# A change to a kernel

A Trainium2 kernel in raw Bass. Each change is traced through the code before it is run; then its result is given, and at the end why.

## The inputs

From the reference program:

~~~python
D_MODEL = 1024
BATCH = 1
SEQ = 2048
DEPTH = 2
DEC_BATCH = 8
DEC_SEQ = 1
PAST_LEN = 4096
PAGE_SIZE = 128
HEAD_DIM = 64
GROUP_W = D_MODEL // 4
CONV_W = GROUP_W
CONV_K = 3
RWKV_W = GROUP_W
RWKV_HEADS = RWKV_W // HEAD_DIM
LORA_W = 64
LORA_A = 64
RWKV_SHIFT_W = 3 * RWKV_W + LORA_W + LORA_A
MLA_HEADS = GROUP_W // HEAD_DIM
Q_RANK = 256
KV_RANK = 128
NOPE_DIM = 64
ROPE_DIM = 32
V_DIM = HEAD_DIM
MLA_W = MLA_HEADS * V_DIM
N_MEM = 256
MEM_HEADS = 4
MEM_W = MEM_HEADS * HEAD_DIM
D_MIX = CONV_W + RWKV_W + MLA_W + MEM_W
IN_SPLITS = (CONV_W, CONV_W, CONV_W, CONV_W, RWKV_SHIFT_W, RWKV_W, Q_RANK, KV_RANK, ROPE_DIM, MLA_W, MEM_W, MEM_W)
D_IN = 4 * CONV_W + RWKV_SHIFT_W + RWKV_W + Q_RANK + KV_RANK + ROPE_DIM + MLA_W + 2 * MEM_W
RWKV_SPLITS = (RWKV_W, RWKV_W, RWKV_W, LORA_W, LORA_A)
Q_BLOCK = 128
RMS_EPS = 1e-6
LNX_EPS = 64e-5
ROPE_BASE = 10000.0
DECAY_SCALE = 0.6065306597
MLA_SCALE = (NOPE_DIM + ROPE_DIM) ** -0.5
NEG_INF = -1e30
~~~

The reference program's inputs, by name, type and shape:

~~~text
x_prompt: float32 [1, 2048, 1024]
x_sample: float32 [8, 1, 1024]
cache_ckv: float32 [2, 320, 128, 128]
cache_krope: float32 [2, 320, 128, 32]
cache_mem_k: float32 [2, 8, 256, 4, 64]
cache_mem_v: float32 [2, 8, 256, 4, 64]
state_conv: float32 [2, 8, 2, 256]
state_rwkv_shift: float32 [2, 8, 896]
state_rwkv: float32 [2, 8, 4, 64, 64]
page_table: int32 [8, 32]
mem_prompt: float32 [1, 256, 1024]
pre_norm_g: float32 [2, 1024]
post_norm_g: float32 [2, 1024]
w_in: float32 [2, 1024, 3360]
w_out: float32 [2, 1024, 1024]
conv_w: float32 [2, 3, 256]
rwkv_mu: float32 [2, 896]
rwkv_w0: float32 [2, 256]
rwkv_w2: float32 [2, 64, 256]
rwkv_a0: float32 [2, 256]
rwkv_a2: float32 [2, 64, 256]
rwkv_k_k: float32 [2, 256]
rwkv_k_a: float32 [2, 256]
rwkv_r_k: float32 [2, 4, 64]
rwkv_lnx_g: float32 [2, 256]
rwkv_lnx_b: float32 [2, 256]
mla_q_norm_g: float32 [2, 256]
mla_w_uq: float32 [2, 256, 384]
mla_kv_norm_g: float32 [2, 128]
mla_w_uk: float32 [2, 128, 4, 64]
mla_w_uv: float32 [2, 128, 4, 64]
mem_norm_g: float32 [2, 1024]
w_mem_k: float32 [2, 1024, 256]
w_mem_v: float32 [2, 1024, 256]
~~~

## The kernel

This version passes the check below. Parts that the changes do not touch are left out, as marked.

~~~python
from contextlib import ExitStack
import concourse.bass as bass
import numpy as np
from concourse import mybir
F32 = mybir.dt.float32
BF16 = mybir.dt.bfloat16
I32 = mybir.dt.int32
ALU = mybir.AluOpType
ACT = mybir.ActivationFunctionType
AX = mybir.AxisListType.X
MULT, ADD, SUB, POW, MAX, MIN = ALU.mult, ALU.add, ALU.subtract, ALU.pow, ALU.max, ALU.min
P = 128
D = 1024
KD = D // P
L = 2
S = 2048
NS = 8
T = 256
NB = S // T
# ... lines 20 to 22 left out
NH = 4
PAST, PAGE, NPHYS = 4096, 128, 320
NPG = PAST // PAGE
R, RD, NOPE = 128, 32, 64
# ... lines 27 to 34 left out
GROUPS = [("wlal", 1792, 128), ("k", 1280, 256), ("r", 1024, 256), ("v", 1536, 256), ("ckv", 2432, 192),
          ("qd", 2176, 256), ("mq", 2848, 256), ("cx", 512, 256), ("cc", 256, 256), ("cb", 0, 256),
          ("cg", 768, 256), ("rg", 1920, 256), ("ag", 2592, 256), ("mg", 3104, 256)]
NG = len(GROUPS)
TILES = [(g, i, 128 * i, min(128, w - 128 * i)) for g, (_, _, w) in enumerate(GROUPS) for i in range((w + 127) // 128)]
NTILES = len(TILES)
BY_ACT = {"wlal", "k", "r", "v", "ckv", "qd", "mq", "cx"}
ACT_TILES = [t for t, x in enumerate(TILES) if GROUPS[x[0]][0] in BY_ACT]
LAST = [max(t for t, x in enumerate(TILES) if x[0] == g) for g in range(NG)]
DVE_TILES = [t for t, x in enumerate(TILES) if GROUPS[x[0]][0] not in BY_ACT]
OUT_ORDER = [0, 1, 4, 5, 6, 7, 2, 3]
PAIRS = [t for t, x in enumerate(TILES) if t < 17 and x[1] == 0 and GROUPS[x[0]][2] == 256]
NPAIR = len(PAIRS)
# ... lines 48 to 66 left out
def loads_of_slot(g):
    return 16 * sum(2 if GROUPS[q][1] == 0 else 1 for q in range(g % 2, g + 1, 2))
# ... lines 69 to 96 left out
class Block:
    def __init__(self, l, block, m=None, e=None):
        self.m, self.e = m, e
        self.l, self.block, self.prompt = l, block, block is not None
        self.px = l * IT + block + 1 if self.prompt else l * IT
        self.ot = l * IT + (block if self.prompt else NB)
        if self.prompt:
            self.it, self.ip, self.tok, self.n, self.tiles = l * NB + block, l * NB + block, block * T, T, 2
        else:
            self.n, self.tiles = NS, 1
        self.ns = NS if block == 0 else 0
        self.unit = l * NS + block - 1 if block else None
        self.steps = 0
        self.turns = self.prompt and block + 1 < NB
        self.last = self.prompt and block + 1 == NB
        self.bank = 0 if self.last else 4
        self.fast = bool(block)
        self.fp = l * (NB - 1) + block - 1 if self.fast else None
class Sig:
    def __init__(self, ctx, nc, name, n, base=0):
        self.h, self.n, self.base = ctx.enter_context(nc.semaphore(name)), n, base
    def at(self, it, k):
        return it * self.n + (k + self.base)
def build_program(nc, a):
    ctx = ExitStack()
    with ctx:
        def sb(name, shape, dt=F32):
            return ctx.enter_context(nc.sbuf_tensor(name, shape, dt))
        begun = []
        def sig(name, n, base=0):
            s = Sig(ctx, nc, name, n, base)
            if base:
                begun.append(s)
# ... lines 130 to 138 stand in the diff
        pr = sb("pr", [P, 7, T + 1])
        halo = sb("halo", [P, 7])
# ... lines 141 to 156 left out
        postg = sb("postg", [P, D])
        cs = sb("cs", [NOPE + RD, 2, T])
        xin = sb("xin", [P, 2, D])
# ... lines 160 to 185 left out
        PP = [ctx.enter_context(nc.psum_tensor(f"bank{i}", [P, 512], F32)) for i in range(8)]
        tsum = wout[:, :, :].rearrange("p a (b k t) -> p (a b) k t", b=2, k=KD // 2)
# ... lines 188 to 214 left out
        PTe = [[whole(t) for t in (T1, T2, T3, eP)],
               [pr[:, 2 * i:2 * i + 2, 1:1 + T].rearrange("p a (b q) -> p a b q", b=2) for i in range(3)] + [whole(Ls)]]
# ... lines 217 to 219 left out
        shn = Q96f[0:NS, 0:896]
        cvn = qr[0:2 * NS, 0, :]
# ... lines 222 to 228 stand in the diff
        pieces = [Gf[:, 0:1024], Gf[:, 1024:2048], KRf, Sm[:, :, :].rearrange("p a k -> p (a k)")]
        krg = OO[:, :, :].rearrange("p a t -> p (a t)")
# ... lines 231 to 238 left out
        woutq = [wout[:, 0, :], wout[:, 1, :], flat4(PT), flat4(XX)]
        woutd = [wout[:, 0, :], wout[:, 1, :]] + [winf[:, i * D:(i + 1) * D] for i in range(4)] \
            + [kv[:, 6144 + i * D:6144 + (i + 1) * D] for i in range(2)]
# ... lines 242 to 245 left out
        def small(o, k, rows=slice(0, P)):
            return kv[rows, 7680 + o:7680 + o + k * NS].rearrange("p (k b) -> p k b", b=NS)
# ... lines 248 to 257 left out
        def K(name, n=None, m=P):
            w = dict(CONSTS)[name] if n is None else n
# ... lines 260 to 265 left out
        mgram = K("mgram").rearrange("p (a q) -> p a q", a=3)
        mlev = K("mlev").rearrange("p (a q) -> p a q", a=6)
# ... lines 268 to 274 stand in the diff
        s_mw = sig("memory_weights_loaded", 32)
        s_vt = sig("vectors_transposed", 1)
# ... lines 277 to 279 left out
        s_mem = {n: sig("mem_" + n, c, int(n == "out")) for n, c in dict(ss=2, xn=2, tp=2, hT=1, kv=2, kvr=1, kt=1, out=64, pw=2, pr=2).items()}
# ... lines 281 to 294 left out
        s_wi = [sig(f"w_in_loaded{i}", loads_of_slot(NG - 2 + i)) for i in range(2)]
        s_pj = sig("projected", NTILES, base=1)
        s_pa = sig("projection_read", NTILES)
# ... lines 298 to 304 stand in the diff
        s_sac = sig("sample_scalar_steps_done", max(SAC.values()))
        s_spo = sig("sample_roots_done", 3)
        s_sbk = sig("sample_banks_read", 5)
        s_scs = sig("sample_rope_loaded", 48)
# ... lines 309 to 317 stand in the diff
        s_sqd = sig("squares_summed", 3)
        s_bor = sig("bonus_read", 1)
# ... lines 320 to 324 left out
        s_kc = sig("rotary_columns_copied", 1)
# ... lines 326 to 374 left out
        s_wou = sig("w_out_used", KD, base=1)
# ... lines 376 to 401 left out
        s_dxe = sig("decode_exponentials", 1)
# ... lines 403 to 409 stand in the diff
        def sample_rows(l):
            return xres[l, S:S + NS, :] if l else a["x_sample"][:, 0, :]
        blk = ctx.enter_context(nc.Block())
        def prompt_loop(eng, body, l):
            for m in range(NB // 2):
                for e in range(2):
                    body(Block(l, m * 2 + e, m, e), m, e)
# ... lines 417 to 435 left out
        def _(sp):
            for s in begun:
                sp.sem_inc(s.h, 1)
            sp.dma_start(cst[:, :], a["cst"]).then_inc(s_const.h, 16)
            sp.dma_start(fmask[:, :], a["fm"]).then_inc(s_const.h, 16)
            sp.wait_ge(s_const.h, 32)
            def memory_loads(l):
                sl = bass.ds(l, 1)
                sp.wait_ge(s_pj.h, s_pj.at(l * NB, 0))
                sp.dma_start(memx, a["mem_prompt"][0].rearrange("(t p) d -> p t d", p=P)).then_inc(s_mtl.h, 16)
                def rows(name, src):
                    n = dict(VECS)[name]
                    sp.dma_start(vecrow[VOFF[name]:VOFF[name] + n, :], src.rearrange("a (n p) -> (a n) p", p=P)).then_inc(s_lvl.h, 16)
                sp.wait_ge(s_vr.h, s_vr.at(l, 0))
                rows("pre", a["pre_norm_g"][sl, :])
                rows("conv", a["conv_w"][sl].rearrange("a k c -> a (k c)"))
                rows("mu", a["rwkv_mu"][sl, :])
                rows("w0", a["rwkv_w0"][sl, :])
                rows("a0", a["rwkv_a0"][sl, :])
                rows("kk", a["rwkv_k_k"][sl, :])
                rows("ka", a["rwkv_k_a"][sl, :])
                rows("rk", a["rwkv_r_k"][sl].rearrange("a h d -> a (h d)"))
                rows("lg", a["rwkv_lnx_g"][sl, :])
                rows("lb", a["rwkv_lnx_b"][sl, :])
                rows("qn", a["mla_q_norm_g"][sl, :])
                rows("kn", a["mla_kv_norm_g"][sl, :])
                rows("mn", a["mem_norm_g"][sl, :])
                wm = kv[:, 0:4096].rearrange("p (k n) -> p k n", k=KD)
# ... lines 464 to 469 left out
            for l in range(L):
                sl = bass.ds(l, 1)
                count = [0]
                def put(dst, src):
                    sp.dma_start(dst, src).then_inc(s_lw.h, 16)
# ... lines 475 to 478 left out
                def load_x(px, tok):
                    sp.wait_ge(s_xn.h, s_xn.at(px, 0))
                    if px == l * IT + 2:
                        sp.sem_inc(s_x.h, 16)
# ... lines 483 to 489 stand in the diff
                for p in (0, RD, NOPE):
                    sp.dma_start(scs[p:p + RD, :, :], csd[:, :, S:S + NS].rearrange("c p t -> p c t")).then_inc(s_scs.h, 16)
                put(postg[:, :], a["post_norm_g"][sl, :].broadcast_to([P, D]))
# ... lines 493 to 502 left out
                def block(B):
                    rope_rows(B)
                    for g in range(2 if B.block else 0, NG):
# ... lines 506 to 517 stand in the diff
                    for p in (0, NOPE):
                        sp.dma_start(cs[p:p + RD, :, 0:n], csd[:, :, bass.ds(tok, n)].rearrange("c p t -> p c t")).then_inc(s_cs.h, 16)
                def store_rows(ot, tok):
                    sp.wait_ge(s_of.h, s_of.at(ot, 1))
                    o = xres[l + 1:l + 2, bass.ds(tok, T), :].rearrange("a (t p) d -> p (a t) d", p=P)
                    sp.dma_start(o, xin[:, :, :]).then_inc(s_od.h, 16)
                def memory_rows(u, it):
                    sp.wait_ge(s_lvr.h, s_lvr.at(it, 1))
                    b = u % NS
                    sp.dma_start(dmk[:, :, :], a["cache_mem_k"][sl, b].rearrange("a (t p) h d -> p (a t) (h d)", p=P)).then_inc(s_dml.h, 16)
# ... lines 528 to 533 stand in the diff
                        sp.wait_ge(s_pj.h, s_pj.at(ip, LAST[g - 2] + 1))
# ... lines 535 to 541 stand in the diff
                        sp.wait_ge(s_wou.h, s_wou.at(it, 0))
                    elif i < 4 and last:
                        sp.wait_ge(s_pj.h, s_pj.at(ip, 25))
# ... lines 545 to 552 left out
                def prompt_block(B, m, e):
                    block(B)
                    if B.block + 1 < NB:
# ... lines 556 to 558 left out
                    if B.block + 1 < NB:
# ... lines 560 to 562 left out
                    if B.turns:
# ... lines 564 to 566 left out
                    sp.dma_start(xin[:, :, :], prompt_rows(l, B.tok)).then_inc(s_xl.h, 16)
                    for i in range(6, KD):
# ... lines 569 to 595 left out
                B = Block(l, None)
                if l + 1 < L:
# ... lines 598 to 606 left out
                sp.dma_start(xin[0:NS, 0, :], sample_rows(l)).then_inc(s_xl.h, 16)
            sp.wait_ge(s_od.h, L * IT * s_od.n + 1)
            sp.wait_ge(s_state.h, L * s_state.n + 1)
            sp.wait_ge(s_sts.h, L * s_sts.n)
            sp.wait_ge(s_co.h, L * NB * s_co.n + 1)
            sp.wait_ge(s_sco.h, L * s_sco.n)
            sp.wait_ge(s_mem["out"].h, L * s_mem["out"].n + 1)
        @blk.tensor
        def _(pe):
            def mm(out, lhsT, rhs, start=True, stop=True):
                return pe.matmul(out, lhsT, rhs, start=start, stop=stop, skip_group_check=True)
# ... lines 618 to 622 left out
            def turn_memory(l):
                for j in range(2):
                    pe.wait_ge(s_mem["xn"].h, s_mem["xn"].at(l, j + 1))
                    for dt in range(KD):
# ... lines 627 to 629 left out
            def turn_x(px, j, k=1, bank=6):
# ... lines 631 to 633 left out
                for dt in range(KD):
# ... lines 635 to 638 left out
            def tile(B, t, k0=0, k1=KD):
                g, i, c, f = TILES[t]
                bank = tile_bank(t)
                if k0 == 0:
                    if i == 0:
                        pe.wait_ge(s_wi[g % 2].h, s_wi[g % 2].at(B.ip, loads_of_slot(g)))
                    if f == 64:
                        pe.wait_ge(s_kc.h, s_kc.at(B.ip, 1))
                    if B.fast and t in (7, 8):
                        pe.wait_ge(s_pp.h, s_pp.at(B.fp, 2))
                    elif B.fast and t in (17, 18):
                        pe.wait_ge(s_pp.h, s_pp.at(B.fp, NPAIR))
# ... lines 651 to 661 left out
                        pe.wait_ge(s_pa.h, s_pa.at(B.ip, t - 1))
                if f == 64:
# ... lines 664 to 688 stand in the diff
                elif i in (2, 3, 5):
                    pe.wait_ge(s_pp.h, s_pp.at(B.fp, {2: 1, 3: 3, 5: 4}[i]))
                elif i == 4:
# ... lines 692 to 711 stand in the diff
                    pe.wait_ge(s_sbk.h, s_sbk.at(B.l, B.block))
                if B.fast:
# ... lines 714 to 737 left out
            def rest(B, n):
# ... lines 739 to 773 left out
                    else:
                        tile(B, 19 + (s - 34) // 8, (s - 34) % 8, (s - 34) % 8 + 1)
# ... lines 776 to 782 stand in the diff
                                  pr[r0:r0 + 64, 6, 1:1 + B.n])
                last.then_inc(s_lo.h, 1)
# ... lines 785 to 794 left out
            def rwkv_chunks(B):
                ip = B.ip
                if B.fast:
                    pe.wait_ge(s_pp.h, s_pp.at(B.fp, 6))
# ... lines 799 to 802 left out
                def natural(j):
# ... lines 804 to 806 left out
                    for p in range(2):
                        for i, src in enumerate((pr[:, 4 + p, 1 + j * P:1 + (j + 1) * P], Kt[:, p, j * P:(j + 1) * P],
                                                 Bp[:, p, j * P:(j + 1) * P])):
                            tr(PP[4 + p][:, i * P:(i + 1) * P], src, P)
# ... lines 811 to 822 left out
                def grams(j):
                    for p in range(2):
                        for col, src in ((0, Bp), (P, Kt)):
                            for c in range(2):
                                for h in range(2):
                                    last = mm(PP[2 * j + h][half(c), p * T + col:p * T + col + P], src[half(h), p, tok(j, c)],
# ... lines 829 to 1222 left out
            pe.wait_ge(s_const.h, 32)
            for l in range(L):
# ... lines 1225 to 1228 left out
                pe.wait_ge(s_mem["hT"].h, s_mem["hT"].at(l, 1))
# ... lines 1230 to 1282 left out
        def _(v):
# ... lines 1284 to 1294 left out
            def normalise_memory(l):
                for j in range(2):
                    v.wait_ge(s_mem["ss"].h, s_mem["ss"].at(l, j + 1))
                    last = v.tensor_scalar(st[:, 4 + j:5 + j], st[:, j:j + 1], 1.0 / D, EPS, MULT, ADD)
                    inverse_roots(s_mem["pw"], s_mem["pr"], last, l, j + 1)
# ... lines 1300 to 1302 left out
            def take_memory(l):
# ... lines 1304 to 1306 left out
                last.then_inc(s_mem["hT"].h, 1)
            def seen_tiles(B, k):
                v.wait_ge(s_pa.h, s_pa.at(B.ip, k))
            def token_sums(B):
                h = [[hT[:, a * 4:(a + 1) * 4, j * P:(j + 1) * P] for j in range(2)] for a in range(2)]
                v.wait_ge(s_hT.h, s_hT.at(B.px + 1, 2))
                v.wait_ge(s_wou.h, s_wou.at(B.ot, 6))
                v.tensor_tensor(tsum[:, 0], h[0][1], h[0][0], SUB)
                v.tensor_tensor(tsum[:, 2], h[1][1], h[0][1], SUB)
                drain()
                v.tensor_tensor(tsum[:, 1], h[1][1], tsum[:, 0], SUB)
                drain()
                v.tensor_tensor(tsum[:, 3], h[1][0], tsum[:, 1], SUB).then_inc(s_tc.h, 1)
            def take_pair(B, i, dst):
                t = PAIRS[i]
                X, Y = (PP[tile_bank(t + a)][:, :].rearrange("p (q t) -> p q t", q=4) for a in range(2))
                v.wait_ge(s_p1.h, s_p1.at(B.fp, i + 1))
                v.tensor_tensor(dst[:, 0, :].rearrange("p (a t) -> p a t", a=2), X[:, 1:3, :],
                                first[i % 2].unsqueeze(1).broadcast_to([P, 2, P]), ADD)
                drain()
                v.wait_ge(s_pj.h, s_pj.at(B.ip, t + 2))
                v.tensor_tensor(partial, Y[:, 0:2, :], dst[:, 0, P:T].unsqueeze(1).broadcast_to([P, 2, P]), ADD)
                drain()
                v.tensor_tensor(dst[:, 0, P:T], Y[:, 2, :], partial[:, 0, :], ADD)
                v.tensor_tensor(dst[:, 1, 0:P], Y[:, 3, :], partial[:, 1, :], ADD)
                v.tensor_tensor(dst[:, 1, P:T], Y[:, 0, :], partial[:, 1, :], ADD).then_inc(s_pp.h, 1)
                drain()
            def shift(B, a0, a1, seen):
                n = B.n
                if B.fast and a1 - a0 == 2:
                    take_pair(B, seen // 2 - 1, pr[:, a0:a1, 1:1 + n])
                else:
                    seen_tiles(B, seen)
                cur = pr[:, a0:a1, 1:1 + n]
                d = T3[:, 0:a1 - a0, 0:n]
                v.tensor_copy(halo[:, a0:a1], pr[:, a0:a1, n:n + 1].rearrange("p a o -> p (a o)"))
                v.tensor_tensor(d, pr[:, a0:a1, 0:n], cur, SUB)
# ... lines 1344 to 1347 left out
                v.tensor_copy(pr[:, a0:a1, 0:1], halo[:, a0:a1].unsqueeze(2)).then_inc(s_shift.h, 1)
                drain()
            def rwkv_prepare(B):
                it, n = B.it, B.n
                kx, rx, vx = (pr[:, i:i + 2, 1:1 + n] for i in (2, 0, 4))
# ... lines 1353 to 1362 left out
                    decode_memory_scores(B.unit)
                shift(B, 4, 6, 7)
# ... lines 1365 to 1371 stand in the diff
                for p in range(2):
                    v.tensor_tensor_scan(Ls[:, p, :], K("scan"), sw[:, p, :], 0.0, MULT, ADD)
                drain()
                v.tensor_tensor(T3[:, :, :], Ls[:, :, :], sw[:, :, :], SUB).then_inc(s_sg.h, 1)
                if B.fast:
# ... lines 1377 to 1393 left out
                if B.fast:
# ... lines 1395 to 1416 left out
                if B.fast:
# ... lines 1418 to 1426 left out
            def bonus(B):
                n = B.n
                v.wait_ge(s_sqd.h, s_sqd.at(B.it, 3))
                v.tensor_tensor(bon[:, :, 0:n], halves(3, n), pr[:, 4:6, 1:1 + n], MULT).then_inc(s_bor.h, 1)
# ... lines 1431 to 1437 left out
            def convolution_input(B):
                if not B.fast:
# ... lines 1440 to 1474 left out
            def rwkv_chunks(B):
# ... lines 1476 to 1480 left out
                for j in range(2):
# ... lines 1482 to 1496 left out
                    for c in range(2):
                        Q, X = slice(64 * c, 64 * c + 64), slice(64 - 64 * c, 128 - 64 * c)
# ... lines 1499 to 1501 left out
                    v.tensor_tensor(xi, K("id64").unsqueeze(1).broadcast_to([P, 2 * NH, 64]), xi, SUB).then_inc(s_grr.h, 1)
# ... lines 1503 to 1506 left out
                for lev in range(5):
# ... lines 1508 to 1514 left out
                    for j in range(2):
# ... lines 1516 to 1521 left out
                        v.tensor_tensor(XI[j][:, 0, 2:4, :], XI[j][:, 0, 2:4, :], d, SUB).then_inc(s_xxr.h, 1)
                    drain()
                for j in range(2):
                    for c in range(2):
                        Q = slice(64 * c, 64 * c + 64)
# ... lines 1527 to 1648 left out
            def sample_latents(B):
# ... lines 1650 to 1679 left out
                src = PP[1][:, 0:32].rearrange("p (h b) -> p b h", h=NH)
# ... lines 1681 to 1746 left out
            def sample_states(l, steps):
# ... lines 1748 to 1750 left out
                for i in steps:
                    spread(l, i)
                    v.wait_ge(s_spe.h, s_spe.at(l, SPE["spread"] + i))
                    for q in range(2):
                        rows = PP[q][:, :].rearrange("p (a j) -> p a j", j=64)
# ... lines 1756 to 1821 left out
            def decode_shift(n):
# ... lines 1823 to 1830 left out
                v.tensor_tensor(sd[:, 40:48].rearrange("p (t h) -> p t h", t=2), sd[:, 64:72].rearrange("p (t h) -> p t h", t=2),
                                PP[7][:, 404:408].unsqueeze(1).broadcast_to([P, 2, NH]), SUB).then_inc(s_dm2.h, 1)
# ... lines 1833 to 1846 left out
            def sample_memory(l):
                v.reciprocal(msum[:, :, :, :].rearrange("p b a h -> p (b a h)"), msum[:, :, :, :].rearrange("p b a h -> p (b a h)"))
                drain()
                for h in range(2):
                    H = slice(64 * h, 64 * h + 64)
# ... lines 1852 to 1865 left out
            v.wait_ge(s_const.h, 32)
# ... lines 1867 to 1946 left out
        def _(act):
            ctx.enter_context(nc.allow_non_contiguous_dma(reason="rows of small states"))
            act.wait_ge(s_const.h, 32)
            for l in range(L):
                sl, sn = bass.ds(l, 1), bass.ds(l + 1, 1)
                def memory_squares(l):
                    act.wait_ge(s_mtl.h, s_mtl.at(l, 16))
                    for j in range(2):
                        act.activation(junk[:, j * D:(j + 1) * D], memx[:, j, :], ACT.Square, accum_out=st[:, j:j + 1]).then_inc(s_mem["ss"].h, 1)
# ... lines 1956 to 1965 left out
                def sum_squares(px, tiles=2, out=flat3(OO)):
# ... lines 1967 to 1970 left out
                    for j in range(tiles):
                        if j:
                            act.drain()
                        act.activation(out[:, 0:D], rows_of(px)[:, j, :], ACT.Square, accum_out=st[:, j:j + 1]).then_inc(s_ss.h, 2 // tiles)
# ... lines 1975 to 1980 left out
                def take_h(px, j, cols, k=1, bank=6):
                    act.wait_ge(s_xt.h, s_xt.at(px, j + k))
                    w = cols.stop - cols.start
                    for dt in range(KD):
                        last = act.mul(hT[:, dt, cols], PP[bank + dt // 4][:, (dt % 4) * P:(dt % 4) * P + w], V("pre", dt))
# ... lines 1986 to 1988 left out
                def take_tile(B, t, o):
                    f = TILES[t][3]
                    bank = tile_bank(t)
                    act.wait_ge(s_pj.h, s_pj.at(B.ip, t + 1))
                    if f == 64:
                        if B.ns:
# ... lines 1995 to 2001 left out
                    if B.ns:
                        act.activation(sproj[0:f, t, :], PP[bank][0:f, T:T + NS], ACT.Copy)
                    tiles = {7: 7, 17: 9}.get(t, 1) if B.fast else 1
                    act.activation(o, PP[bank][0:o.shape[0], 0:T], ACT.Copy).then_inc(s_pa.h, tiles)
                def copy_first(B, i):
                    act.wait_ge(s_px.h, s_px.at(B.fp, i + 1))
                    if i >= 2:
                        act.wait_ge(s_pp.h, s_pp.at(B.fp, i - 1))
                    act.activation(first[i % 2], PP[tile_bank(PAIRS[i])][:, 0:P], ACT.Copy).then_inc(s_p1.h, 1)
                def begin(B):
                    it, n, w = B.it, B.n, min(B.n, P)
                    dst = {"wlal": pr[:, 6:7], "k": pr[:, 2:4], "r": pr[:, 0:2], "v": pr[:, 4:6], "qd": qd,
                           "mq": mq, "cx": cxs}
                    def take(name):
                        for t, (g, i, c, f) in enumerate(TILES):
                            if GROUPS[g][0] != name:
                                continue
                            if B.fast and t in PAIRS:
                                copy_first(B, PAIRS.index(t))
# ... lines 2021 to 2032 left out
                    def halves(bank, m, parts=P):
# ... lines 2034 to 2040 stand in the diff
                    take("k")
# ... lines 2042 to 2047 left out
                    for p in range(2):
                        act.activation(sw[:, p, 0:n], halves(4, n)[:, p, :], ACT.Tanh, bias=nvec[:, p:p + 1], scale=0.5)
                        last = act.activation(aa[:, p, 0:n], halves(5, n)[:, p, :], ACT.Tanh, bias=nvec[:, 2 + p:3 + p], scale=0.5)
                    last.then_inc(s_lor.h, 1)
# ... lines 2052 to 2106 left out
                def finish(B):
                    it, w = B.ot, min(B.n, P)
                    act.wait_ge(s_wou.h, s_wou.at(it, KD))
# ... lines 2110 to 2114 left out
                    if not B.prompt:
                        act.wait_ge(s_of.h, s_of.at(it, 1))
                        act.dma_start(xres[sn, S:S + NS, :].rearrange("a p d -> p (a d)"), xin[0:NS, 0, :]).then_inc(s_od.h, 16)
# ... lines 2118 to 2122 left out
                def block(B, m, e):
# ... lines 2124 to 2134 left out
                    def queries(i):
                        act.wait_ge(s_qp.h, s_qp.at(B.it, i + 1))
                        H = slice(2 * i, 2 * i + 2)
# ... lines 2138 to 2140 left out
                        act.activation(Q96[NOPE:NOPE + RD, H, :], x[NOPE + RD:P], ACT.Copy).then_inc(s_qpr.h, 1)
# ... lines 2142 to 2153 left out
                    def gate(x, g):
                        act.drain()
                        act.activation(g[:, :, :], x, ACT.Tanh, scale=0.5).then_inc(s_ge.h, 1)
# ... lines 2157 to 2176 left out
                    for out, src in ((a["ckv"], ckvN), (a["krope"], kro[:, :, :])):
                        act.dma_start(out[sl, bass.ds(B.tok, T), :].rearrange("a (t p) c -> p (a t) c", p=P), src).then_inc(s_co.h, 16)
# ... lines 2179 to 2252 left out
                    if B.turns:
# ... lines 2254 to 2271 left out
                def sample_gates():
                    act.wait_ge(s_sdv.h, s_sdv.at(l, SDV["shifted"]))
                    act.activation(sge, sproj[:, 19:27, :], ACT.Tanh, scale=0.5)
                    act.activation(spr[0:64, 6, :], spr[0:64, 6, :], ACT.Tanh).then_inc(s_sac.h, 1)
                    act.wait_ge(s_spe.h, s_spe.at(l, SPE["lora"]))
                    for p in range(2):
                        c = slice(p * NS, (p + 1) * NS)
                        act.activation(ssw[:, p, :], PP[0][:, c], ACT.Tanh, bias=nvec[:, p:p + 1], scale=0.5)
                        last = act.activation(saa[:, p, :], PP[1][:, c], ACT.Tanh, bias=nvec[:, 2 + p:3 + p], scale=0.5)
# ... lines 2281 to 2284 left out
                act.mul(nvec[:, 0:2], V("w0", 0, 2), 0.5)
                act.mul(nvec[:, 2:4], V("a0", 0, 2), 0.5)
# ... lines 2287 to 2293 stand in the diff
                sum_squares(px + 1, 2, junk)
                act.wait_ge(s_xt.h, s_xt.at(px, 2))
# ... lines 2296 to 2304 left out
                if l + 1 < L:
                    memory_squares(l + 1)
                finish(Block(l, None))
        @blk.gpsimd
        def _(pool):
# ... lines 2310 to 2312 left out
            pool.wait_ge(s_const.h, 32)
# ... lines 2314 to 2327 left out
            def x_roots(px, tiles=2):
                k = 2 // tiles
                for j in range(tiles):
# ... lines 2331 to 2333 left out
                    pool.tensor_scalar(st[:, 4 + j:5 + j], st[:, 4 + j:5 + j], 1.0 / D, EPS, MULT, ADD)
# ... lines 2335 to 2340 left out
            for l in range(L):
                def memory_roots(l):
                    for j in range(2):
                        root(s_mem["pw"], s_mem["pr"], l, j + 1, st[:, 4 + j:5 + j])
# ... lines 2345 to 2354 left out
                def gather(b, q):
                    dst, cache, g = (pieces[q], "cache_ckv", 16) if q < 4 else (krg, "cache_krope", 4)
# ... lines 2357 to 2384 stand in the diff
                        x_roots(B.px + 1)
                    pool.wait_ge(s_y.h, s_y.at(B.ip, 4))
                    for q in range(3):
                        gather(B.block, q)
# ... lines 2389 to 2396 stand in the diff
                        pool.tensor_tensor(sinv, sinv, mhalf[:, :].unsqueeze(2).broadcast_to([P, 2, NS]), POW).then_inc(s_spo.h, 1)
                    out_roots(B)
                prompt_loop(lambda: pool, block, l)
                if l + 1 < L:
                    memory_roots(l + 1)
                out_roots(Block(l, None))
    return nc
_OUTS = [("xres", (L + 1, S + T, D)), ("ckv", (L, S + NS, R)), ("krope", (L, S + NS, RD)),
         ("mem_k", (L, NM, 256)), ("mem_v", (L, NM, 256)), ("conv_p", (L, 2, 256)), ("conv_s", (L, NS, 2, 256)),
         ("shift_p", (L, 896)), ("shift_s", (L, NS, 896)), ("st_p", (L, NH, HD, HD)), ("st_s", (L, NS, NH, HD, HD))]
def kernel(**inputs):
# ... lines 2408 to 2413 left out
    arrays["cs"] = rope_tables()
    q, c = np.arange(P)[:, None], np.arange(P)[None, :]
    arrays["fm"] = np.where(c <= q, 0.0, NEG).astype(ml_dtypes.bfloat16)
    args = {k: nc.dram_tensor(f"in_{k}", x.shape, mybir.dt.from_np(x.dtype), kind="ExternalInput").ap()
# ... lines 2418 to 2423 stand in the diff
    return (g["xres"][L, :S][None], g["xres"][L, S:S + NS][:, None],
            g["ckv"][:, :S][:, None], g["ckv"][:, S:][:, :, None],
            g["krope"][:, :S][:, None], g["krope"][:, S:][:, :, None],
            g["mem_k"].reshape(L, 1, NM, NH, HD), g["mem_v"].reshape(L, 1, NM, NH, HD),
            g["conv_p"][:, None], g["conv_s"], g["shift_p"][:, None], g["shift_s"],
            g["st_p"][:, None], g["st_s"])
~~~

## The check

Each version is built for the chip and then run in the instruction-level simulator with its race detector on. The run must end, and the outputs must be finite and agree with the reference within bounds. A version can fail by a data race, a semaphore race, a deadlock, NaN or inf, wrong values, a read of memory that it has not written, or a refusal by the build. The simulator fills memory that was never written with NaN and refuses most reads of bytes that still belong to an earlier tile.

## Change 1, to the kernel above

~~~diff
--- before.py
+++ after.py
@@ -130,9 +130,8 @@
             return s
         cst = sb("cst", [P, NCONST])
         fmask = sb("fmask", [P, P], BF16)
-        win = sb("win", [P, 2, KD, 256])
+        win = sb("win", [P, 2, 7 * KD // 2 * P])
         wout = sb("wout", [P, 2, D])
-        wsum = sb("wsum", [P, 2, 3, KD // 2, P])
         hT = sb("hT", [P, KD, T + NS])
         sproj = sb("sproj", [P, NTILES, NS])
         mix = sb("mix", [P, 8, T])
@@ -222,7 +221,9 @@
         memx = hT[:, :, :].rearrange("p k t -> p (k t)")[:, 0:2 * D].rearrange("p (j d) -> p j d", j=2)
         xfirst = kv[:, 4096:6144].rearrange("p (j d) -> p j d", j=2)
         memT = kv[:, 8192:10240].rearrange("p (k n) -> p k n", k=KD)
-        winf = win[:, :, :, :].rearrange("p s k n -> p (s k n)")
+        winf = win[:, :, :].rearrange("p s n -> p (s n)")
+        win2 = [win[:, s, 0:KD * 256].rearrange("p (k n) -> p k n", k=KD) for s in range(2)]
+        win7 = [win[:, s, :].rearrange("p (m k n) -> p m k n", m=7, k=KD // 2) for s in range(2)]
         Gf = G[:, :, :, :].rearrange("p h a t -> p (h a t)")
         KRf = KR[:, :, :, :, :].rearrange("p a j k t -> p (a j k t)")
         XXf = XX[:, :, :, :].rearrange("p h a t -> p (h a t)")
@@ -268,7 +269,6 @@
         def bc(ap, shape):
             return ap.broadcast_to(shape)
         s_const = sig("const_loaded", 0)
-        s_xfill = sig("row_tile_filled", 0)
         s_lvl = sig("layer_vectors_loaded", 16 * len(VECS))
         s_lw = sig("layer_weights_loaded", 16 * 9)
         s_mtl = sig("memory_tokens_loaded", 16)
@@ -298,7 +298,9 @@
         s_px = sig("pair_first_bank_done", NPAIR)
         s_p1 = sig("pair_first_product_copied", NPAIR)
         s_pp = sig("pair_read", NPAIR)
-        s_ws = sig("weight_sums_ready", 4 * NPAIR)
+        s_ws = sig("weight_sums_ready", NPAIR)
+        s_wst = [sig(f"weight_sums_stored{i}", 0) for i in range(2)]
+        s_wy = [sig(f"pair_second_weights_loaded{i}", 16 * sum(p[0] % 2 == i for p in map(TILES.__getitem__, PAIRS))) for i in range(2)]
         s_tc = sig("token_sums_ready", 1)
         s_spe = sig("sample_products_done", max(SPE.values()))
         s_sdv = sig("sample_vector_steps_done", max(SDV.values()))
@@ -309,9 +311,8 @@
         s_sco = sig("sample_latents_written", 32)
         s_cv = sig("convolution_input_ready", 1)
         s_shift = sig("token_shift_done", 4)
-        s_th = sig("tanh_ready", 1)
         s_lo = sig("lora_done", 1)
-        s_lor = sig("lora_read", 1)
+        s_lor = sig("lora_scalar_steps_done", 2)
         s_sg = sig("decay_summed", 1)
         s_dec = sig("decay_factors_ready", 1)
         s_sq = sig("squares_ready", 3)
@@ -403,7 +404,15 @@
         s_dv = sig("decode_values_done", 1)
         s_dvc = sig("decode_values_copied", 1)
         s_dvt = sig("decode_values_joined", 1)
-        xres, csd = a["xres"], a["cs"]
+        xres, csd, wfast = a["xres"], a["cs"], a["wfast"]
+        def pair_of(g):
+            return PAIRS.index(LAST[g] - 1) if LAST[g] - 1 in PAIRS else None
+        def turn_of_slot(i):
+            return sum(TILES[PAIRS[q]][0] % 2 == TILES[PAIRS[i]][0] % 2 for q in range(i + 1))
+        STORED = [32 * sum(TILES[t][0] % 2 == s for t in PAIRS) for s in range(2)]
+        REPACKED = 16 * NPAIR
+        def stored(l, s, n):
+            return l * (STORED[s] + REPACKED) + n
         def prompt_rows(l, tok):
             rows = xres[l, tok:tok + T, :] if l else a["x_prompt"][0, tok:tok + T, :]
             return rows.rearrange("(t p) d -> p t d", p=P)
@@ -483,7 +492,7 @@
                     sp.dma_start(xin[:, :, :], prompt_rows(l, tok)).then_inc(s_x.h, 16)
                 sp.wait_ge(s_xn.h, s_xn.at(l * IT, 0))
                 if l == 0:
-                    sp.dma_start(xin[NS:P, 0, :], a["x_prompt"][0, 0:P - NS, :]).then_inc(s_xfill.h, 16)
+                    sp.dma_start(xin[NS:P, 0, :], a["x_prompt"][0, 0:P - NS, :]).then_inc(s_const.h, 16)
                     sp.dma_start(xin[0:NS, 0, :], sample_rows(l)).then_inc(s_x.h, 16)
                 else:
                     sp.sem_inc(s_x.h, 16)
@@ -506,12 +515,31 @@
                         if g == 3 and B.block:
                             store_rows(B.ot - 1, B.tok - T)
                         if g == 11:
+                            if not B.block:
+                                for s in range(2):
+                                    sp.wait_ge(s_wst[s].h, stored(l, s, STORED[s]))
                             out_weights(B.ot, B.ip, 0)
                             out_weights(B.ot, B.ip, 1)
                         if g == 6 and B.turns:
                             sp.wait_ge(s_od.h, s_od.at(B.ot, 0))
                             load_x(B.px + 1, B.tok + T)
+                        if not B.block and g >= 2 and pair_of(g - 2) is not None:
+                            store_sums(pair_of(g - 2))
                         in_weights(B.ip, g)
+                        if not B.block and g in (10, 11, 12):
+                            for i in {10: (0, 1, 2), 11: (3, 4), 12: (5, 6)}[g]:
+                                repack(i)
+                def store_sums(i):
+                    s = TILES[PAIRS[i]][0] % 2
+                    sp.wait_ge(s_ws.h, s_ws.at(l, i + 1))
+                    sp.dma_start(wfast[l, i, :, 4 * 512:7 * 512], win[:, s, 4 * 512:7 * 512]).then_inc(s_wst[s].h, 16)
+                    sp.dma_start(wfast[l, i, :, 2 * 512:3 * 512], wout[:, s, 0:512]).then_inc(s_wst[s].h, 16)
+                def repack(i):
+                    c = GROUPS[TILES[PAIRS[i]][0]][1]
+                    rows = a["w_in"][l, :, c:c + P].rearrange("(k p) n -> p k n", p=P)
+                    sp.dma_start(wfast[l, i, :, 0:2 * 512].rearrange("p (k n) -> p k n", n=P), rows).then_inc(s_wst[0].h, 16)
+                    rows = a["w_in"][l, D // 2:D, c + P:c + 2 * P].rearrange("(k p) n -> p k n", p=P)
+                    sp.dma_start(wfast[l, i, :, 3 * 512:4 * 512].rearrange("p (k n) -> p k n", n=P), rows).then_inc(s_wst[1].h, 16)
                 def rope_rows(B):
                     tok, n = B.tok, B.n
                     sp.wait_ge(s_kvd.h, s_kvd.at(B.it, 0))
@@ -528,6 +556,10 @@
                     sp.dma_start(dmv[:, :, :], a["cache_mem_v"][sl, b].rearrange("a (t p) h d -> p (a t) (h d)", p=P)).then_inc(s_dml.h, 16)
                 def in_weights(ip, g):
                     _, c0, w = GROUPS[g]
+                    i = pair_of(g)
+                    if ip % NB and i is not None:
+                        pair_weights(ip, g, i)
+                        return
                     if g < 2:
                         sp.wait_ge(s_pj.h, s_pj.at(ip - 1, LAST[NG - 2 + g] + 1) if ip % NB else s_pj.at(ip, 0))
                     else:
@@ -535,7 +567,23 @@
                     w = 160 if GROUPS[g][0] == "ckv" else w
                     src = a["w_in"][sl, :, c0:c0 + w].rearrange("a (k p) n -> p (a k) n", p=P)
                     for k0, k1 in ([(0, KD)] if c0 else [(1, KD), (0, 1)]):
-                        sp.dma_start(win[:, g % 2, k0:k1, 0:w], src[:, k0:k1, :]).then_inc(s_wi[g % 2].h, 16)
+                        sp.dma_start(win2[g % 2][:, k0:k1, 0:w], src[:, k0:k1, :]).then_inc(s_wi[g % 2].h, 16)
+                def pair_weights(ip, g, i):
+                    s, fp = g % 2, l * (NB - 1) + ip % NB - 1
+                    before = pair_of(g - 2) if g >= 2 else None
+                    if i == 0:
+                        for q in range(2):
+                            sp.wait_ge(s_wst[q].h, stored(l, q, STORED[q] + REPACKED))
+                    if g < 2:
+                        sp.wait_ge(s_pj.h, s_pj.at(ip - 1, LAST[NG - 2 + g] + 1))
+                    elif before is None:
+                        sp.wait_ge(s_pj.h, s_pj.at(ip, LAST[g - 2] + 1))
+                    else:
+                        sp.wait_ge(s_px.h, s_px.at(fp, before + 1))
+                    sp.dma_start(win[:, s, 0:3 * 512], wfast[l, i, :, 0:3 * 512]).then_inc(s_wi[s].h, 16)
+                    if before is not None:
+                        sp.wait_ge(s_pj.h, s_pj.at(ip, LAST[g - 2] + 1))
+                    sp.dma_start(win[:, s, 3 * 512:7 * 512], wfast[l, i, :, 3 * 512:7 * 512]).then_inc(s_wy[s].h, 16)
                 def out_weights(it, ip, i):
                     last = ip % NB == NB - 1
                     if i < 2:
@@ -664,25 +712,23 @@
                     for k in range(KD):
                         for j in range(2):
                             n = P + j * B.ns
-                            last = mm(PP[bank][64 * j:64 * j + 64, 0:n], win[:, g % 2, k, c:c + 64], hT[:, k, j * P:j * P + n], k == 0, k == KD - 1)
+                            last = mm(PP[bank][64 * j:64 * j + 64, 0:n], win2[g % 2][:, k, c:c + 64], hT[:, k, j * P:j * P + n], k == 0, k == KD - 1)
                     last.then_inc(s_pj.h, 1)
                     return
                 for k in range(k0, k1):
-                    last = mm(PP[bank][0:f, 0:T + B.ns], win[:, g % 2, k, c:c + f], hT[:, k, 0:T + B.ns], k == 0, k == KD - 1)
+                    last = mm(PP[bank][0:f, 0:T + B.ns], win2[g % 2][:, k, c:c + f], hT[:, k, 0:T + B.ns], k == 0, k == KD - 1)
                 if k1 == KD:
                     last.then_inc(s_pj.h, 1)
             def pair(B, i):
                 t = PAIRS[i]
                 g = TILES[t][0]
-                w, x, s = win[:, g % 2], hT, wsum[:, (B.fp * NPAIR + i) % 2]
-                halfK = KD // 2
+                w, halfK = win7[g % 2], KD // 2
                 X, Y = tile_bank(t), tile_bank(t + 1)
                 def product(bank, q, weights, tokens):
                     for k in range(halfK):
                         last = mm(PP[bank][:, q * P:(q + 1) * P], weights[:, k, :], tokens[:, k, :], k == 0, k == halfK - 1)
                     return last
-                A = [[w[:, a * halfK:(a + 1) * halfK, f * P:(f + 1) * P] for a in range(2)] for f in range(2)]
-                H = [[x[:, a * halfK:(a + 1) * halfK, j * P:(j + 1) * P] for j in range(2)] for a in range(2)]
+                H = [[hT[:, a * halfK:(a + 1) * halfK, j * P:(j + 1) * P] for j in range(2)] for a in range(2)]
                 pe.wait_ge(s_wi[g % 2].h, s_wi[g % 2].at(B.ip, loads_of_slot(g)))
                 if i == 1:
                     pe.wait_ge(s_pa.h, s_pa.at(B.ip, 1))
@@ -692,20 +738,17 @@
                     pe.wait_ge(s_pa.h, s_pa.at(B.ip, 9))
                 elif i == 6:
                     pe.wait_ge(s_rw.h, s_rw.at(B.it, 1))
-                n = B.fp * NPAIR + i
-                product(X, 0, A[0][0], H[0][0])
-                product(X, 1, A[0][1], H[1][0])
+                product(X, 0, w[:, 0], H[0][0])
+                product(X, 1, w[:, 1], H[1][0])
                 if i == 0:
                     pe.wait_ge(s_tc.h, s_tc.at(B.fp, 1))
-                pe.wait_ge(s_ws.h, 4 * n + 2)
-                product(X, 2, s[:, 0], tsum[:, 1]).then_inc(s_px.h, 1)
+                product(X, 2, w[:, 2], tsum[:, 1]).then_inc(s_px.h, 1)
                 decode(B.unit, t)
-                product(Y, 3, A[1][1], tsum[:, 3])
-                product(Y, 0, A[1][0], tsum[:, 0])
-                pe.wait_ge(s_ws.h, 4 * n + 3)
-                product(Y, 1, s[:, 1], tsum[:, 2])
-                pe.wait_ge(s_ws.h, 4 * n + 4)
-                product(Y, 2, s[:, 2], H[1][1]).then_inc(s_pj.h, 2)
+                pe.wait_ge(s_wy[g % 2].h, s_wy[g % 2].at(B.fp, 16 * turn_of_slot(i)))
+                product(Y, 3, w[:, 3], tsum[:, 3])
+                product(Y, 0, w[:, 4], tsum[:, 0])
+                product(Y, 1, w[:, 5], tsum[:, 2])
+                product(Y, 2, w[:, 6], H[1][1]).then_inc(s_pj.h, 2)
                 decode(B.unit, t + 1)
             def project(B):
                 if 1 <= B.block <= 5:
@@ -776,7 +819,7 @@
                 B.steps += n
             def lora(B):
                 pe.wait_ge(s_of.h, s_of.at(B.ot, 0))
-                pe.wait_ge(s_th.h, s_th.at(B.it, 1))
+                pe.wait_ge(s_lor.h, s_lor.at(B.it, 1))
                 for r0, bank in ((0, 4), (64, 5)):
                     for p in range(2):
                         last = mm(halves(bank, B.n)[:, p, :], w2a2[r0:r0 + 64, p * P:(p + 1) * P],
@@ -1365,7 +1408,7 @@
                 if B.block:
                     decode_max(B.unit)
                     decode_shift(B.unit)
-                v.wait_ge(s_lor.h, s_lor.at(it, 1))
+                v.wait_ge(s_lor.h, s_lor.at(it, 2))
                 v.tensor_scalar(s_, s_, 0.5, 0.5, MULT, ADD)
                 v.tensor_scalar(a_, a_, 0.5, 0.5, MULT, ADD)
                 drain()
@@ -2034,7 +2077,7 @@
                         return PP[bank][0:parts, :].rearrange("p (a t) -> p a t", a=2)[:, :, 0:m]
                     def tanh():
                         act.wait_ge(s_shift.h, s_shift.at(it, 1))
-                        act.activation(pr[0:64, 6, 1:1 + n], pr[0:64, 6, 1:1 + n], ACT.Tanh).then_inc(s_th.h, 1)
+                        act.activation(pr[0:64, 6, 1:1 + n], pr[0:64, 6, 1:1 + n], ACT.Tanh).then_inc(s_lor.h, 1)
                     take("wlal")
                     if not B.block:
                         tanh()
@@ -2287,7 +2330,7 @@
                 act.drain()
                 px = l * IT
                 act.wait_ge(s_mem["tp"].h, s_mem["tp"].at(l, 2))
-                act.wait_ge(s_xfill.h, 16)
+                act.wait_ge(s_const.h, 48)
                 sum_squares(px, 1, junk)
                 normalise(px, 0, 2)
                 act.wait_ge(s_xn.h, s_xn.at(px, 2))
@@ -2357,28 +2400,29 @@
                     pool.indirect_dma_start(dst, None, a[cache].rearrange("l n (g k) r -> (l n g) (k r)", g=g),
                                             bass.IndirectOffsetOnAxis(ap=idc[:, q, b:b + 1], axis=0)).then_inc(s_dg[q].h, 16)
                 def weight_sums(B, i):
-                    g, n = TILES[PAIRS[i]][0], B.fp * NPAIR + i
-                    w, s, q = win[:, g % 2], wsum[:, n % 2], 4
-                    A = [[w[:, a * q:(a + 1) * q, f * P:(f + 1) * P] for a in range(2)] for f in range(2)]
-                    pool.wait_ge(s_wi[g % 2].h, s_wi[g % 2].at(B.ip, loads_of_slot(g)))
-                    if i >= 2:
-                        pool.wait_ge(s_pj.h, s_pj.at(B.ip, PAIRS[i - 2] + 2))
+                    g = TILES[PAIRS[i]][0]
+                    s, q, n = g % 2, KD // 2, turn_of_slot(i)
+                    A = [[win2[s][:, a * q:(a + 1) * q, f * P:(f + 1) * P] for a in range(2)] for f in range(2)]
+                    second = wout[:, s, 0:512].rearrange("p (k n) -> p k n", k=q)
+                    pool.wait_ge(s_wi[s].h, s_wi[s].at(B.ip, loads_of_slot(g)))
+                    if n == 1:
+                        pool.wait_ge(s_pj.h, s_pj.at(B.ip, 0))
                     else:
-                        pool.wait_ge(s_pj.h, s_pj.at(B.ip - 1, 17))
-                    pool.tensor_tensor(A[1][0], A[1][0], A[1][1], ADD).then_inc(s_ws.h, 1)
+                        pool.wait_ge(s_wst[s].h, stored(l, s, 32 * (n - 1)))
+                    pool.tensor_tensor(win7[s][:, 4], A[1][0], A[1][1], ADD)
                     pool.drain()
-                    pool.tensor_tensor(s[:, 0], A[1][0], A[0][0], SUB).then_inc(s_ws.h, 1)
+                    pool.tensor_tensor(second, win7[s][:, 4], A[0][0], SUB)
                     pool.drain()
-                    pool.tensor_tensor(s[:, 1], A[1][1], s[:, 0], SUB).then_inc(s_ws.h, 1)
-                    pool.tensor_tensor(s[:, 2], A[0][1], s[:, 0], SUB).then_inc(s_ws.h, 1)
+                    pool.tensor_tensor(win7[s][:, 5], A[1][1], second, SUB)
+                    pool.tensor_tensor(win7[s][:, 6], A[0][1], second, SUB).then_inc(s_ws.h, 1)
                 def block(B, m, e):
-                    if B.fast:
-                        weight_sums(B, 1)
-                        weight_sums(B, 2)
+                    if not B.block:
+                        for i in range(3):
+                            weight_sums(B, i)
                     pool.wait_ge(s_wi[0].h, s_wi[0].at(B.ip, loads_of_slot(4)))
-                    pool.tensor_copy(win[:, 0, :, 160:176], win[:, 0, :, 144:160])
-                    pool.tensor_copy(win[:, 0, :, 176:192], win[:, 0, :, 128:144]).then_inc(s_kc.h, 1)
-                    if B.fast:
+                    pool.tensor_copy(win2[0][:, :, 160:176], win2[0][:, :, 144:160])
+                    pool.tensor_copy(win2[0][:, :, 176:192], win2[0][:, :, 128:144]).then_inc(s_kc.h, 1)
+                    if not B.block:
                         for i in range(3, NPAIR):
                             weight_sums(B, i)
                     if B.turns:
@@ -2389,8 +2433,6 @@
                     pool.wait_ge(s_mo.h, s_mo.at(B.ip, 1))
                     gather(B.block, 3)
                     gather(B.block, 4)
-                    if B.turns:
-                        weight_sums(Block(l, B.block + 1), 0)
                     step = {0: SDV["roots"], 1: SDV["key_roots"], 4: SDV["variance"]}
                     if B.block in step:
                         pool.wait_ge(s_sdv.h, s_sdv.at(l, step[B.block]))
@@ -2418,6 +2460,7 @@
             for k, x in arrays.items()}
     for k, shape in _OUTS:
         args[k] = nc.dram_tensor(f"out_{k}", shape, F32, kind="ExternalOutput").ap()
+    args["wfast"] = nc.dram_tensor("wfast", (L, NPAIR, P, 7 * KD // 2 * P), F32, kind="Internal").ap()
     build_program(nc, args)
     r = run_bass_kernel_spmd(nc, [{f"in_{k}": x for k, x in arrays.items()}], core_ids=[0])
     g = {k: r.results[0][f"out_{k}"] for k, _ in _OUTS}
~~~

### Trace

1. The hunks in order.
   - `win` grows to `[P, 2, 3584]` and `wsum` (3072 floats a partition) goes. `win` goes from 4096 to 7168 floats, so SBUF use is unchanged.
   - `winf`, `win2` and `win7` become views of `win`.
   - `s_xfill` is folded into `s_const`, and `s_th` into `s_lor` (2 per block).
   - `s_ws` counts 1 per pair. `s_wst[2]` and `s_wy[2]` are new, with `pair_of`, `turn_of_slot`, `STORED`, `REPACKED`, `stored`.
   - The SP queue gains `store_sums`, `repack`, `pair_weights`, and a wait at `g == 11`.
   - PE `pair` reads seven weight panels from `win7`.
   - Pool `weight_sums` runs in block 0 only, and uses `wout[:, s, 0:512]`.
   - DRAM tensor `wfast` is new.

2. Constants. Tiles: wlal 0, k 1-2, r 3-4, v 5-6, ckv 7-8, qd 9-10, mq 11-12, cx 13-14, cc 15-16. So `PAIRS` = 1, 3, 5, 9, 11, 13, 15, in groups 1, 2, 3, 5, 6, 7, 8, and `NPAIR` = 7. Slot 0 holds groups 2, 6, 8; slot 1 holds 1, 3, 5, 7. `STORED` = [96, 128], and `REPACKED` = 112 on each semaphore. Per layer `s_wst` rises by 208 and 240. `repack` gives 16 to each semaphore per pair, and 7 × 16 = 112 agrees.

3. The views: does `in_weights` overwrite sums not yet stored? `win2[s]` covers floats 0:2048 of a slot, and the sums are `win7[s][:, 4..6]`, floats 2048:3584. They are disjoint, so a store of sums may stay in flight under the next load. The raw weights that Pool reads are in 0:2048, and `store_sums(pair_of(g - 2))` makes SP wait on `s_ws` before `in_weights(B.ip, g)`. Closed.

4. `weight_sums`. The two dependent steps are split by `pool.drain()`. The last two instructions both read `second`, which is drained. Only the last increments `s_ws`; each Q7 core takes its queue strictly in order per the Trainium skill's GPSIMD and TensorE pages, and completion needs all eight cores, so the earlier output has landed too. Operands are SBUF and legal for Pool. Next turn in a slot: `s_wst[s]` at `32 * (n - 1)`. For pair 6 (slot 0, n = 3) this is 64, from pairs 1 and 4; for pair 5 (slot 1, n = 4) it is 96. Can a repack fill these counts? The first `repack` is issued at g = 10, after SP has waited `s_ws` for pair 6, which follows every Pool wait. No repack increment can precede those waits.

5. The `s_const` merge: can the third 16 satisfy a wait for 32? SP itself does `sp.wait_ge(s_const.h, 32)` before it issues the fill of `xin[NS:P, 0, :]`, so the first two are complete. The 48 wait needs all three. Closed.

6. The `s_lor` merge. ScalarE posts tanh as 2·it + 1 and the two activation pairs as 2·it + 2, in its strict order. PE waits for 1, VectorE for 2, and the second needs PE's `s_lo` in between. No count is ambiguous.

7. The SP loop of block 0, late trips.
   - g = 9: `pair_of(7)` = 5, so `store_sums(5)` stores slot 1. Its two DMAs bring 32 to `s_wst[1]`, total 128.
   - g = 10: `pair_of(8)` = 6, so `store_sums(6)` issues two DMAs on `s_wst[0]`, total 96. Then `in_weights(B.ip, 10)`, which waits only on `s_pj`. Then `for i in {10: (0, 1, 2), ...}[g]: repack(i)` issues three DMAs on `s_wst[0]` and three on `s_wst[1]`, 48 each.
   - g = 11: first `sp.wait_ge(s_wst[s].h, stored(l, s, STORED[s]))`, 96 and 128 in layer 0, then `out_weights(B.ot, B.ip, 0)` and `1`.

8. Does the g = 11 wait prove that the stores have landed? On slot 0, Pool's wait proves 64 before pair 6. Issued since: 32 from the store of pair 6 and 48 from repacks 0 to 2. The wait needs 96, so 32 of 80 possible increments. The repacks alone can supply 64 + 48 = 112. On slot 1, 96 is proved by the wait before pair 5; 32 come from the store of pair 5 and 48 from repacks, and 128 needs any 32. The repacks can supply that as well.

9. Is there another order between the stores and the repacks? All are on the SP queue. The Trainium skill on DMA engines says that completion is not FIFO per issuing engine, and that increments of two DMAs in flight on one semaphore can fill each other's count. Between `store_sums(6)` and `repack(0)` the printed waits are those of `in_weights` on `s_pj`, which PE advances without touching `s_wst`. Nothing printed makes SP wait for the store. So the wait can be met by increments other than the ones it is meant for.

10. Consequence. `store_sums(6)` reads `wout[:, 0, 0:512]` as its DMA source. `woutq[0]` and `woutq[1]` are `wout[:, 0, :]` and `wout[:, 1, :]`, which `out_weights` writes after the wait. The first lines of `out_weights` are left out, but its visible waits are on PE counters such as `s_wou` and `s_pj`; `wfast` stores are not in those counts. The same fault thus leaves the overwrite of that source with no semaphore wait that proves the store complete.

11. The later full wait. `pair_weights` with i = 0 waits `STORED + REPACKED`, 208 and 240, which are all the increments of the layer. That count is exact. Repacks write `wfast` panels 0, 1, 3 and stores write 2, 4, 5, 6; no overlap. `wfast` is thereby written in full before it is read.

12. `pair_weights` and `pair`. Where the slot held a pair before, panels 0 to 2 land in floats 0:1536 after `s_px`, when PE has finished the X panels of that pair, and else after `s_pj`; panels 3 to 6 follow a wait for `s_pj` in both cases. PE waits `s_wi`, then `s_wy` at 16 × turn, totals 48 and 64 per block, matching `s_wy`'s n. Closed. Panel order agrees with the old products: index 4 is A10 + A11, 5 is A11 − second, 6 is A01 − second.

13. `winf` pieces of `woutd` now split at other slot borders: piece 3072:4096 spans both slots. The deciding waits of `out_weights` are partly left out, so no finding rests on it.

14. Weighing. Arithmetic, layout and the other semaphore merges hold. The g = 11 wait on `s_wst` comes after three repacks have been issued on the same two semaphores, and the threshold can be reached without the stores. This is met in the first block of layer 0, on any schedule as an unordered increment against a wait. The forecast is a semaphore race.

Verdict before the run: it fails with a semaphore race (chance of passing: 6 in 100).

### Result

The version failed with a semaphore race.

~~~text
SemaphoreRace: SP (I-163) waits for semaphore $141 weight_sums_stored0 >= 96, which can be met by SP (I-151) (incremented it to 80), SP (I-152) (incremented it to 96) and also by SP (I-157) (incremented it to 128), SP (I-159) (incremented it to 144): on hardware the wait may pass after either.
~~~

## Trying a fix

Step 8 found it: I-163 is the slot 0 wait at `g == 11`; I-151 and I-152 (80, 96) are `store_sums(6)`; I-157 and I-159 (128, 144) are `repack(1)` and `repack(2)`. The wait must precede every `repack`, for both slots, so it moves to `g == 10`.

~~~diff
--- before.py
+++ after.py
@@ -516,7 +516,4 @@
                             store_rows(B.ot - 1, B.tok - T)
                         if g == 11:
-                            if not B.block:
-                                for s in range(2):
-                                    sp.wait_ge(s_wst[s].h, stored(l, s, STORED[s]))
                             out_weights(B.ot, B.ip, 0)
                             out_weights(B.ot, B.ip, 1)
@@ -527,4 +524,7 @@
                             store_sums(pair_of(g - 2))
                         in_weights(B.ip, g)
+                        if not B.block and g == 10:
+                            for s in range(2):
+                                sp.wait_ge(s_wst[s].h, stored(l, s, STORED[s]))
                         if not B.block and g in (10, 11, 12):
                             for i in {10: (0, 1, 2), 11: (3, 4), 12: (5, 6)}[g]:
~~~

At `g == 10` only stores can have raised the two semaphores in this layer, 96 and 128 in all, so both waits are exact. Every `repack` is ordered after them, and so are the `wout` writes at `g == 11`. All awaited stores are already issued, so the wait adds no cycle. The full counts 208 and 240 stay. The remaining risk is a second fault that the first one hid, likely in left-out lines around `wout` or `win`. Chance of passing: 83 in 100.

The patched version passed the check.

The run confirms that the moved waits close the race and that no second fault shows in the simulator; the patched version was not run on a chip. The patch cures the fault on both slots. Moving the wait ahead of every `repack` is one cure, not the only one: the first three repacks could also have moved behind the wait at `g == 11`. It gives up the overlap of block 0's last `store_sums` with `repack(0)` to `repack(2)`. The slot 1 half was not tested alone. The forecast's pointer to left-out lines was a guess, and no fault appeared there.

## Why change 1 failed

The rule follows from the message and is backed by the Trainium skill's DMA page: where DMAs share a semaphore, an increment that a wait does not count has to be ordered after that wait, or after the increments that it does count. The first three repacks were ordered after neither; the message names the second and the third.

Before the change the weight sums lay in `wsum` and `win`, were never stored to DRAM, and did not touch `wout`. There was thus no store that `out_weights` had to wait for.

On a chip the wait can pass early too. The DMA page says that completion is not FIFO per issuing engine, and that DMAs sharing a semaphore can fill each other's count. `out_weights` may then be issued while a store is in flight. Whether that does damage was not run.

The trace in hindsight. Steps 7 to 9 decided it, and they hold: three repacks issued ahead of the g = 11 wait, and 32 of 80 possible increments enough to meet 96.

Recounted: `STORED` [96, 128], `REPACKED` 112, totals 208 and 240, and `win` at 4096 + 3072 = 7168 floats.

Step 10 is wrong that the first lines of `out_weights` are left out. They are printed, and for `i < 2` the branch holds one wait, `sp.wait_ge(s_wou.h, s_wou.at(it, 0))`. What is left out is the end of the function with its DMAs, so that they write `wout` is read from `woutq` and `woutd`. Step 13 rests on left-out lines and says so. Step 8's matching race on slot 1 (128 wanted, 96 proved, 80 in flight) is not named by the message; the patched version orders that slot as well. It changes nothing but the place of the two waits, so its pass settles the doubts of steps 3 to 6, 11 and 12 for this check.

To carry over. When a change adds DMAs to a semaphore that an existing wait counts, check that each increment the wait does not count is ordered after the wait, or after the increments that it counts. Issue order on one queue does not separate their increments.
